# A change to a kernel

A Trainium2 kernel in Tile. Each change is traced through the code before it is run; then its result is given, and at the end why.

## The inputs

From the reference program:

~~~python
D_MODEL = 1024
BATCH = 1
SEQ = 512
DEPTH = 2
N_MIXERS = 4
DN_ALPHA = (2.0 * DEPTH) ** 0.25
DN_BETA = (8.0 * DEPTH) ** -0.25
LN_EPS = 1e-5
GDN_HEADS = 8
GDN_DK = D_MODEL // GDN_HEADS
GDN_DV = D_MODEL // GDN_HEADS
GDN_CONV = 4
GDN_CHUNK = 64
RET_HEADS = 4
RET_DK = D_MODEL // RET_HEADS
RET_DV = 2 * D_MODEL // RET_HEADS
RET_CHUNK = 128
RET_ROPE_BASE = 10000.0
GMLP_CHUNK = 128
GMLP_WIDTH = 2 * D_MODEL
GMLP_GROUPS = 8
SB_HEADS = 16
SB_DH = D_MODEL // SB_HEADS
SB_BLOCK = 128
FFN_HIDDEN = ((8 * D_MODEL // 3 + 255) // 256) * 256
FFN_CONV = 3
F32 = jnp.float32
DEPTH_2 = 1
HG_HEADS = 4
HG_HD = 128
HG_WIDTH = HG_HEADS * HG_HD
HG_CHUNK = 64
NSA_HEADS = 8
NSA_KV_HEADS = 2
NSA_HD = 64
NSA_GROUP = NSA_HEADS // NSA_KV_HEADS
NSA_WIDTH = NSA_HEADS * NSA_HD
NSA_KV_WIDTH = NSA_KV_HEADS * NSA_HD
N_BRANCH = 3
CMP_BLOCK = 32
CMP_STRIDE = 16
CMP_HIDDEN = 256
SLC_BLOCK = 64
SLC_TOPK = 16
SLC_Q_CHUNK = 64
WIN = 512
WIN_Q_BLOCK = 128
ROPE_DIM = NSA_HD // 4
def setup_inputs(seed=0):
    out = dict(first_inputs(seed))
    for name, value in second_inputs(seed + 1).items():
        if name != "x":
            out[name + "_2"] = value
    return out
def setup_inputs(seed=0):
    import zlib
    import numpy as np
    out = dict(_drawn_inputs(seed))
    spreads = {}
    factors = {'cond_b': 8.0,
     'ada_b': 4.429,
     'ffn_conv_b': 8.0,
     'gdn_norm_w': 8.0,
     'norm1_g_2': 6.833,
     'hg_norm_g_2': 22.073,
     'q_norm_g_2': 93.804,
     'k_norm_g_2': 30.593,
     'pe_cmp_2': 200.0,
     'norm2_g_2': 20.198,
     'conv_b_2': 20.775}
    for name, (base, spread) in spreads.items():
        noise = np.random.default_rng([zlib.crc32(name.encode()), seed]).standard_normal(out[name].shape)
        drawn = base * np.exp(spread * noise) if base else spread * noise
        out[name] = __import__('jax').numpy.asarray(drawn.astype(out[name].dtype))
    for name, factor in factors.items():
        out[name] = (out[name] * factor).astype(out[name].dtype)
    return out
~~~

## The kernel

This version passes the check below. Parts that the changes do not touch are left out, as marked.

~~~python
import math
from contextlib import ExitStack
from itertools import chain
import numpy as np
import concourse.bass as bass
import concourse.tile as tile
from concourse import mybir
from concourse._compat import with_exitstack
import concourse._compat as _compat
def _warn_once_fixed(msg, *args, **kwargs):
    kwargs.pop("level", None)
_compat.warn_once_per_call_stack = _warn_once_fixed
# ... lines 13 to 22 left out
OP = mybir.AluOpType
AX = mybir.AxisListType
PSUM = bass.MemoryType.PSUM
P = 128
T = 512
D = 1024
# ... lines 29 to 52 left out
def shape_constants():
# ... lines 54 to 95 left out
    put("gam", g.reshape(P, 4 * T))
# ... lines 97 to 104 left out
def kernel_body(ctx: ExitStack, tc: tile.TileContext, a, out: bass.AP):
# ... lines 106 to 108 left out
    class Engine:
        def __init__(self, eng):
            self.eng, self.last = eng, None
        def __getattr__(self, name):
            f = getattr(self.eng, name)
            def call(*args, **kw):
                r = f(*args, **kw)
                if strict[0] and self.last is not None:
                    nosync(r, self.last)
                self.last = r
                return r
            return call
    V, A, G, PE = [Engine(e) for e in (nc.vector, nc.scalar, nc.gpsimd, nc.tensor)]
    def nosync(later, earlier):
        tc.add_manual_dep(later.ins, earlier.ins.name,
                          mybir.DependencyInfo(mybir.DependencyClass.NoSync, mybir.DependencyReason.DATA), reason="order")
    cpool = ctx.enter_context(tc.tile_pool(name="cpool", bufs=1))
    wpool = ctx.enter_context(tc.tile_pool(name="wpool", bufs=1))
# ... lines 127 to 133 stand in the diff
        name = SETS.get(func)
        if name is None:
            return A.activation(o, i, func, **kw)
        if table[0] != name:
            load = A.preload_act_table_set(name)
            for u in table[2]:
                nosync(load, u)
            table[:3] = [name, load, []]
        r = A.activation(o, i, func, **kw)
        nosync(r, table[1])
        table[2].append(r)
        return r
    UK = 2
    NA, NZ, NB, NT, NQ, NS = 48, 8, 3, 6, 10, 12
    def at(dt=F32, name="at"):
        return apool.tile([P, T], dt, name=name, tag="a", bufs=NA)
    def zt(dt=F32, name="zt"):
        return apool.tile([P, T], dt, name=name, tag="z", bufs=NZ)
    def bt(dt=F32, name="bt"):
        return apool.tile([P, 2, T], dt, name=name, tag="b", bufs=NB)
    def tt(name="tt"):
        return tpool.tile([P, T], F32, name=name, tag="t", bufs=NT)
    def qt(name="qt", dt=F32):
        return tpool.tile([P, P], dt, name=name, tag="q", bufs=NQ)
    def sm(name="sm", n=64):
        return tpool.tile([P, 64], F32, name=name, tag="s", bufs=NS)[:, :n]
    def mmp(name="mm"):
        return psum.tile([P, T], F32, name=name, tag="mm", bufs=4)
    def psp(name="ps"):
        return psum.tile([P, T], F32, name=name, tag="ps", bufs=4)
# ... lines 164 to 189 left out
    ones = cpool.tile([P, P], F32, name="ones")
# ... lines 191 to 202 left out
    for half, src in ((0, vec), (1, vecb)):
# ... lines 204 to 207 left out
    def col(name, k=0, n=1):
        o = VOFF[name] + k
        return vecT[:, o:o + n]
# ... lines 211 to 215 left out
    def wunit(src, k0, nk, c0):
        raw = ahead.pop((k0, c0)) if (k0, c0) in ahead else wload(src, k0, nk, c0)
        tick()
        return split_unit(raw, nk, 256)
    def split_unit(raw, nk, n):
        hi = wpool.tile([P, UK, 256], F32R, name="wh", tag="wh", bufs=3)[:, :nk, :n]
        lo = wpool.tile([P, UK, 256], F32R, name="wl", tag="wl", bufs=3)[:, :nk, :n]
# ... lines 223 to 226 left out
        PE.matmul(ps, w[0], h[0], start=first, stop=False)
        PE.matmul(ps, w[0], h[1], start=False, stop=False)
        pace[1] = PE.matmul(ps, w[1], h[0], start=False, stop=last)
# ... lines 230 to 236 left out
        for _ in dense_gen(*args, **kw):
            pass
    later = []
    def dense_gen(hs, src, groups, evac, feed=None, split_last=False, late_low=False, mid=None):
        if callable(hs):
            hs = hs()
        kt = len(hs) if feed is None else 8
        def products(k, cells):
# ... lines 245 to 251 left out
            for ps, hi, lo in cells:
                PE.matmul(ps, hi, h[0], start=k == 0, stop=False)
                PE.matmul(ps, lo, h[0], start=False, stop=False)
            for ps, hi, lo in cells:
                pace[1] = PE.matmul(ps, hi, h[1], start=False, stop=k == kt - 1)
        for gn, grp in enumerate(groups):
            pss = []
            for g in grp:
                pss.append([(mmp if len(pss) < 2 else psp)() for _ in range(2)])
            held = []
            for k0 in range(0, kt, UK):
                nk = min(UK, kt - k0)
                if len(hs) <= k0:
                    feed(k0)
                us = [wunit(src, k0, nk, g[0]) for g in grp]
                if split_last and gn == len(groups) - 1 and k0 >= kt - 2 * UK:
                    held += [(k0 + k, us[0][0][:, k], us[0][1][:, k]) for k in range(nk)]
                    continue
                for k in range(nk):
                    products(k0 + k, [(pss[gi][n], hi[:, k, n * P:n * P + P], lo[:, k, n * P:n * P + P])
                                      for gi, (hi, lo) in enumerate(us) for n in range(2)])
# ... lines 273 to 277 left out
            if held:
                for n in range(2):
                    for k, hi, lo in held:
                        products(k, [(pss[0][n], hi[:, n * P:n * P + P], lo[:, n * P:n * P + P])])
                    while later:
                        later.pop(0)[1]()
                    for f in evac(grp[0][1] * 2 + n, pss[0][n]) or []:
                        f()
                yield
# ... lines 287 to 313 stand in the diff
        f = tt("hf")
        V.tensor_scalar(f, src, ca, cb, op0=OP.mult, op1=OP.add)
        act(hi, src, AF.Identity, bias=cb, scale=ca)
        table[3] = V.tensor_sub(lo, f, hi)
        return hi, lo
    def feed_split(hs, k0, src, ca, cb):
        if k0:
            for j in (k0, k0 + 1):
                hs.append(affine_split(src(j), ca(j), cb(j)))
            return
        his, los, fs = [at(F32R, "hh") for _ in range(2)], [at(F32R, "hl") for _ in range(2)], [tt("hf") for _ in range(2)]
        was, strict[0] = strict[0], True
        x0 = src(0)
        table[4] = V.tensor_scalar(his[0], x0, ca(0), cb(0), op0=OP.mult, op1=OP.add)
        act(fs[0], x0, AF.Identity, bias=cb(0), scale=ca(0))
        x1 = src(1)
        act(his[1], x1, AF.Identity, bias=cb(1), scale=ca(1))
        V.tensor_sub(los[0], fs[0], his[0])
        V.tensor_scalar(fs[1], x1, ca(1), cb(1), op0=OP.mult, op1=OP.add)
        table[3] = V.tensor_sub(los[1], fs[1], his[1])
        strict[0] = was
        hs += list(zip(his, los))
    def rsqrt_newton(dst, y0, v, eps, tmp):
        V.scalar_tensor_tensor(tmp, y0, -0.5, y0, op0=OP.mult, op1=OP.mult)
        V.scalar_tensor_tensor(tmp, v, eps, tmp, op0=OP.add, op1=OP.mult)
        V.scalar_tensor_tensor(dst, tmp, 1.5, y0, op0=OP.add, op1=OP.mult)
    X = cpool.tile([P, 8, T], F32, name="X")
    ecol = cpool.tile([P, 8], F32, name="ecol")
    e2col = cpool.tile([P, 8], F32, name="e2col")
    act(e2col, col("c_2", 0, 8), AF.Silu)
    mod = [cpool.tile([P, 48], F32, name=f"mod{l}") for l in range(3)]
    def rows_to_cols(ps, nblk, dst, bias, nq=4):
# ... lines 346 to 424 left out
    jobs, late, adps, cnt, pace = [], [], {}, [0], [1, None]
    def paced(ins):
        if pace[1] is not None:
            tc.add_manual_dep(ins.ins, pace[1].ins.name,
                              mybir.DependencyInfo(mybir.DependencyClass.NoSync, mybir.DependencyReason.DATA),
                              reason="pace")
# ... lines 431 to 436 left out
    def ada_step():
# ... lines 438 to 442 left out
        if len(late) > 1 or (late and not jobs):
            (w, e, m, bname, n, k0, acc), aw = late.pop(0)
            if k0 == 0:
                acc.append(wpool.tile([P, T], F32, name="adacc", tag="adacc", bufs=2))
                paced(V.tensor_scalar(acc[0], aw[:, 0], e[:, 0:1], None, op0=OP.mult))
            else:
                V.scalar_tensor_tensor(acc[0], aw[:, 0], e[:, k0:k0 + 1], acc[0], op0=OP.mult, op1=OP.add)
            V.scalar_tensor_tensor(acc[0], aw[:, 1], e[:, k0 + 1:k0 + 2], acc[0], op0=OP.mult, op1=OP.add)
            if k0 == 6:
                q, v = n % 2, n // 2
                if q == 0:
                    adps[0] = psp("pad")
                ps = adps[0]
                PE.matmul(ps[64 * q:64 * q + 64], ones[:, :64], acc[0], start=True, stop=True,
                          tile_position=(0, 64 * q))
                if q == 1:
                    rows_to_cols(ps, 4, m[:, v * 8:(v + 1) * 8], col(bname, v * 8, 8), 2)
    def tick():
        cnt[0] += 1
        if cnt[0] % pace[0] == 0:
            ada_step()
    def ada_finish():
        while jobs or late:
            ada_step()
    def out_x():
        for i in range(4):
            for hf in range(2):
                po = psp("po")
                for k in range(4):
                    PE.transpose(po[:, k * P:(k + 1) * P], X[:, hf * 4 + k, i * P:(i + 1) * P], ident)
                ob = tt("ob")
                if hf:
                    V.tensor_copy(ob, po)
                else:
                    act(ob, po, AF.Copy)
# ... lines 478 to 484 stand in the diff
            sq = s2 if j == 0 else tt("sq")
            act(sq, X[:, j], AF.Square)
            return sq
        def shift():
            pm = psp("pm")
            PE.matmul(pm, ones, s1, start=True, stop=True)
            act(m0, pm, AF.Copy, scale=1.0 / 512)
            for i in range(8):
                V.tensor_sub(X[:, i], X[:, i], m0)
        def squares():
# ... lines 495 to 500 stand in the diff
            p1, p2 = st["p"] = psp("p1"), psp("p2")
            PE.matmul(p1, ones, s1, start=True, stop=False)
            PE.matmul(p2, ones, s2, start=True, stop=False)
        def evac(j, ps):
            V.scalar_tensor_tensor(X[:, j], ps, gcol[:, j:j + 1], X[:, j], op0=OP.mult, op1=OP.add)
            if j == 1:
                G.tensor_tensor(s1, X[:, 0], X[:, 1], op=OP.add)
            elif j in (2, 3, 4, 5):
                G.tensor_tensor(s1, s1, X[:, j], op=OP.add)
# ... lines 510 to 523 stand in the diff
        act(d2, p1, AF.Square, scale=1.0 / D)
        act(dl, p1, AF.Copy, scale=1.0 / D)
        var = tt("var")
        V.scalar_tensor_tensor(var, p2, 1.0 / D, d2, op0=OP.mult, op1=OP.subtract)
        y0 = tt("y0")
        act(y0, var, AF.Ln, bias=eps_l)
        act(y0, y0, AF.Exp, scale=-0.5)
        for j in range(8):
            if j < 2:
                V.tensor_sub(X[:, j], X[:, j], dl)
# ... lines 534 to 539 stand in the diff
        V.tensor_scalar(g1, mod[l][:, s * 8:s * 8 + 8], 1.0 / ALPHA, 1.0 / ALPHA, op0=OP.mult, op1=OP.add)
        return g1
# ... lines 542 to 566 stand in the diff
            if k0 == 6:
                affine()
        return hs, feed
    def conv(ps, dst, taps, bias=None):
        K = len(taps)
        if bias is None:
            act(dst, ps, AF.Identity, scale=taps[K - 1])
        else:
            act(dst, ps, AF.Identity, scale=taps[K - 1], bias=bias)
# ... lines 576 to 582 stand in the diff
            j = tag % 64
            def g0():
                gate[j] = tt("fgate")
                conv(ps, gate[j], [col("ffn_conv_w", l * 66 + t_ * 22 + j) for t_ in range(3)],
                     col("ffn_conv_b", l * 22 + j))
            def u1():
                if 8 <= j < 14:
                    if j % 2 == 0:
                        hidb[0] = bt(F32R, "ulb")
                    hl = hidb[0][:, j % 2]
                else:
                    hl = (zt if j >= 14 else at)(F32R, "ul")
                hid[j] = split(gate[j], (at, lambda *_: hl), ("uh", "ul"))
            if tag < 64:
                return [g0, lambda: act(gate[j], gate[j], AF.Silu)]
            return [lambda: V.tensor_mul(gate[j], gate[j], ps), u1]
        groups = [[(0, 0), (FF, 32)]]
        for g in range(1, 11):
# ... lines 601 to 607 stand in the diff
        ssq = cpool.tile([P, 64], F32, name="ssq")
        def taps(j):
            return [col("gdn_conv_w", t_ * 24 + j) for t_ in range(4)]
        def transposed(src):
            pt = psp("ptr")
            for c in range(4):
                PE.transpose(pt[:, c * P:(c + 1) * P], src[:, c * P:(c + 1) * P], ident)
            return pt
        def ev(tag, ps):
# ... lines 617 to 631 left out
            def s2():
# ... lines 633 to 643 left out
        dense_fm(hs, w, [[(1024, 0), (1280, 1), (1536, 2)], [(1792, 3)]], ev, feed, mid=mid)
        pab = mmp("pab")
        for k0 in range(0, 8, 4):
# ... lines 647 to 650 left out
            hi, lo = split_unit(abw.rearrange("p k n -> p (k n)").rearrange("p (a b) -> p a b", a=2), 2, 256)
            hi, lo = [x.rearrange("p a b -> p (a b)").rearrange("p (k n) -> p k n", k=4) for x in (hi, lo)]
# ... lines 653 to 660 left out
        u, e1, sp = tt("abu"), tt("abe"), tt("abs")
# ... lines 662 to 672 left out
        cc = cpool.tile([P, 10, 32], F32, name="gdncols")
# ... lines 674 to 688 left out
        def l2norm(o):
# ... lines 690 to 692 left out
            y0, tm = sm("y0", 32), sm("tm", 32)
# ... lines 694 to 705 left out
        for i, v in enumerate((row1, gc)):
            hi = rc[:, 32 * i:32 * i + 32]
# ... lines 708 to 716 left out
        def decayed(h, lhs, rhs, roff, dst):
            pk = psp("pk")
            pr = psp("pr")
# ... lines 720 to 723 left out
            PE.matmul(pr.rearrange("p (c t) -> p c t", c=4), dsel[:, u:u + 1].to_broadcast([P, P]), rt, start=False, stop=True)
            for c in range(4):
                cs = slice(c * P, c * P + P)
                PE.matmul(pk[:, cs], lhs[:, cs], rhs[:, cs], start=True, stop=True)
            for c in range(4):
                j = h * 4 + c
                cs = slice(c * P, c * P + P)
                act(arg[:, cs], pr[:, cs], AF.Exp, bias=ngc[:, j:j + 1])
                V.scalar_tensor_tensor(dst[:, cs], pk[:, cs], rk[:, j:j + 1], arg[:, cs], op0=OP.mult, op1=OP.mult)
        U = {}
        diag = bt(name="diag").rearrange("p a (b c) -> p (a b) c", c=32)
        for h in range(8):
# ... lines 736 to 738 left out
            for b in range(4):
                bs = slice(32 * b, 32 * b + 32)
                if b % 2:
                    V.tensor_copy(diag[bs, 4 * h:4 * h + 4, :], u3[bs, :, bs])
                else:
                    act(diag[bs, 4 * h:4 * h + 4, :], u3[bs, :, bs], AF.Copy)
                G.memset(u3[bs, :, bs], 0.0)
        blk = bt(name="blk").rearrange("p a (b c) -> p (a b) c", c=32)
        V.transpose(blk, diag.rearrange("p h t -> p t h"))
        dv = bt(name="dinv").rearrange("p a (b c) -> p (a b) c", c=32)
        tmp = bt(name="dtmp").rearrange("p a (b c) -> p (a b) c", c=32)
        V.memset(dv, 0.0)
        V.memset(dv.rearrange("p a b -> p (a b)")[:, 0:1024:33], 1.0)
        for s in range(31):
            n, m = 31 - s, s + 1
            x_ = tmp.rearrange("p a b -> p (a b)")[:, :n * m].rearrange("p (a b) -> p a b", b=m)
            G.tensor_tensor(x_, blk[:, s + 1:, s].unsqueeze(2).to_broadcast([P, n, m]),
# ... lines 756 to 766 stand in the diff
        VT = {}
        def four(f, lhs, rhs):
            pq = psp("pq")
            for c in range(4):
                cs = slice(c * P, c * P + P)
                PE.matmul(pq[:, cs], lhs[:, cs], rhs[:, cs], start=True, stop=True)
            return f(pq)
        def acopy(pq):
            o = tt("tb")
            act(o, pq, AF.Copy)
# ... lines 777 to 781 left out
        for h in range(8):
            db = dbd[h % 2]
            for b in range(4):
                bs = slice(32 * b, 32 * b + 32)
                V.tensor_copy(db[bs, :, bs], dcm[bs, 4 * h:4 * h + 4, :])
# ... lines 787 to 795 left out
        ada_jobs(a["ada_w"][0], ecol, mod[0], "ada_b0", range(2, 5))
# ... lines 797 to 803 left out
        S = [Sg[:, h * P:(h + 1) * P] for h in range(8)]
# ... lines 805 to 842 left out
        def step(c, h):
            cs, j, h0 = slice(c * P, c * P + P), h * 4 + c, h // 4 * 4
            d = {}
            def s0():
# ... lines 847 to 858 left out
                p1, p2 = mmp("sc1"), psp("sc2")
# ... lines 860 to 876 left out
            def s2():
# ... lines 878 to 910 left out
    def retention(hs, feed):
# ... lines 912 to 920 left out
        def ev_qk(j, ps):
# ... lines 922 to 924 left out
            p1, p2 = held.pop(j - 1), held.pop(j)
            d1, d2 = at(name="rq1"), at(name="rq2")
            m2, m4 = tt("m2"), tt("m4")
            V.tensor_mul(d1, p1, rot[:, 0])
            V.tensor_mul(m2, p2, rot[:, 1])
            G.tensor_tensor(d1, d1, m2, op=OP.subtract)
            V.tensor_mul(d2, p1, rot[:, 1])
            V.tensor_mul(m4, p2, rot[:, 0])
            G.tensor_tensor(d2, d2, m4, op=OP.add)
# ... lines 934 to 937 left out
        dense_fm(hs, w, [order[:2]] + [[o] for o in order[2:]], ev_qk, feed, late_low=True)
        AT = {}
        for h in range(4):
            tiles = [at(name="AT") for _ in range(2)]
            half = at(name="AT2") if h % 2 == 0 else half
            place = {0: tiles[0], 1: tiles[1][:, :384], 3: tiles[1][:, 384:], 2: half[:, (h % 2) * 256:(h % 2) * 256 + 256]}
            for j in range(4):
                n = T - j * P
                ps = psp("rsc")
# ... lines 947 to 951 left out
        vv = {}
        def ev_v(cc):
            def f(i, ps):
                h, hf = cc // 2, cc % 2
                if hf == 0:
                    vv[i, h] = at(name="rv")
# ... lines 958 to 964 stand in the diff
            gate[j] = zt(name="rg") if j < 8 else at(name="rg") if j < 14 else spare[:, j - 14]
            act(gate[j], ps, AF.Silu)
        dense_fm(hs, w, [[(4096 + g * 256, g)] for g in range(8)], ev_g)
        res = []
        for h in range(4):
            o = []
            st, mv, rsd, tm = sm("bst", 24), sm("bmv", 8), sm("brs", 4), sm("btm", 4)
            for i in range(4):
                po = psp("rpo")
# ... lines 974 to 978 left out
                act(oi, po, AF.Copy)
                o.append(oi)
            act(rsd, mv[:, 1:8:2], AF.Ln, bias=eps_r)
            act(rsd, rsd, AF.Exp, scale=-0.5)
            rsqrt_newton(rsd, rsd, mv[:, 1:8:2], eps_r, tm)
            for i in range(4):
                V.tensor_scalar(o[i], o[i], mv[:, 2 * i:2 * i + 1], rsd[:, i:i + 1], op0=OP.subtract, op1=OP.mult)
            for d in range(4):
                pt = psp("rpt")
                for i in range(4):
                    PE.transpose(pt[:, i * P:(i + 1) * P], o[i][:, d * P:(d + 1) * P], ident)
                g = gate[4 * h + d]
# ... lines 991 to 1005 stand in the diff
        act(y0, y0, AF.Exp, scale=-0.5)
        rsqrt_newton(y0, y0, var, eps_r, tm)
        hs = []
        def row(j):
            t_ = tt("xr")
            r = V.tensor_mul(t_, X[:, j], y0)
            if j > 1:
                nosync(r, table[4])
            return t_
# ... lines 1015 to 1020 stand in the diff
            V.scalar_tensor_tensor(X[:, j], ps, mod[2][:, gi * 8 + j:gi * 8 + j + 1], X[:, j],
                                   op0=OP.mult, op1=OP.add)
            if squares is None:
                return
            sq = s2 if j == 0 else tt("sq")
            act(sq, X[:, j], AF.Square)
            if 0 < j < 6:
                V.tensor_add(s2, s2, sq)
            if j == 5:
                squares.append(psp("prms"))
                later.append([1, lambda: PE.matmul(squares[0], ones, s2, start=True, stop=False)])
            if j > 5:
                PE.matmul(squares[0], ones, sq, start=False, stop=j == 7)
        return dense_gen(hs, src, [[(g * 256, g)] for g in range(4)], evac, split_last=squares is not None)
    def residual2(*args):
        for _ in residual_gen(*args):
            pass
    def ffn2(hs, feed):
        gate, hid, hidb = {}, {}, {}
        def taps(j):
            return [col("conv_w_2", t_ * 44 + j) for t_ in range(3)], col("conv_b_2", j)
        def ev(tag, ps):
# ... lines 1043 to 1047 left out
            def u2():
                if 8 <= j < 14:
                    if j % 2 == 0:
                        hidb[0] = bt(F32R, "ulb")
                    hl = hidb[0][:, j % 2]
                else:
                    hl = (zt if j >= 14 else at)(F32R, "ul")
# ... lines 1055 to 1075 left out
        V.tensor_scalar(rn, rn, magic, None, op0=OP.subtract)
# ... lines 1077 to 1082 left out
        V.tensor_scalar(rn, rc, math.pi, None, op0=OP.is_gt)
# ... lines 1084 to 1093 left out
        V.tensor_scalar(gq, gq, 0.125, None, op0=OP.mult)
# ... lines 1095 to 1097 left out
        paced(V.tensor_tensor(ltm, l0, l1, op=OP.max))
# ... lines 1099 to 1108 left out
    def mixer2(hs, feed):
# ... lines 1110 to 1114 left out
        def ev_h(tag, ps):
            kind, h = tag // 8, tag % 8
            if kind == 0:
# ... lines 1118 to 1127 left out
                def s2():
# ... lines 1129 to 1144 left out
        def ev_kv(br):
            def f(i, ps):
                if br == 0:
                    K[i] = at(name="nK")
                    VV[i] = zt(name="nV")[:, :260].rearrange("p (b g d) -> p b g d", b=2, g=2)
                    V.memset(VV[i][:, :, :, 64:65], 1.0)
                act(K[i][:, br * P:(br + 1) * P], ps[:, :P], AF.Copy)
                if br == 0:
                    act(K[i][:, 384:], ps[:, P:], AF.Copy)
                else:
                    act(VV[i][:, br - 1, :, 0:64], ps[:, P:].rearrange("p (g d) -> p g d", g=2), AF.Copy)
                if br == 2:
                    sq = tt("nsq")
                    G.tensor_tensor(sq[:, :384], K[i][:, :384], K[i][:, :384], op=OP.mult)
                    V.tensor_reduce(ssk[:, i * 6:i * 6 + 6], sq[:, :384].rearrange("p (n d) -> p n d", d=64),
                                    axis=AX.X, op=OP.add)
            return f
        def ev_q(hf):
            def f(i, ps):
                if hf == 0:
                    Q[i] = at(name="nQ")
                act(Q[i][:, hf * 256:(hf + 1) * 256], ps, AF.Copy)
                if hf == 1:
                    sq = tt("nsq")
                    G.tensor_tensor(sq, Q[i], Q[i], op=OP.mult)
                    V.tensor_reduce(ssq_[:, i * 8:i * 8 + 8], sq.rearrange("p (n d) -> p n d", d=64),
                                    axis=AX.X, op=OP.add)
            return f
        def nsa_norm(ss, r_):
            n = ss.shape[1]
            V.tensor_scalar(ss, ss, 1.0 / 64, None, op0=OP.mult)
            act(r_, ss, AF.Ln, bias=eps_r)
            act(r_, r_, AF.Exp, scale=-0.5)
            rsqrt_newton(r_, r_, ss, eps_r, sm("ntm", n))
        def rope(x3, n, i):
            cb = rc[:, i, :].unsqueeze(1).to_broadcast([P, n, 8])
            sb = rs[:, i, :].unsqueeze(1).to_broadcast([P, n, 8])
            ts = [sm("rp%d" % u)[:, :n * 8].rearrange("p (n d) -> p n d", d=8) for u in range(4)]
            V.tensor_tensor(ts[0], x3[:, :, 0:8], cb, op=OP.mult)
            V.tensor_tensor(ts[1], x3[:, :, 8:16], sb, op=OP.mult)
            V.tensor_tensor(ts[2], x3[:, :, 8:16], cb, op=OP.mult)
# ... lines 1186 to 1195 stand in the diff
                "p a b -> p (a b)").rearrange("p (k n) -> p k n", k=4)
            V.memset(gw, 0.0)
            SP.dma_start(gw[:, :, :24], rows(w[k0 * P:(k0 + 4) * P, 3328:3352]))
            hi, lo = split_unit(gw.rearrange("p k n -> p (k n)").rearrange("p (a b) -> p a b", a=2), 2, 256)
            hi, lo = [x.rearrange("p a b -> p (a b)").rearrange("p (k n) -> p k n", k=4) for x in (hi, lo)]
            for k in range(4):
                mm3(pg, (hi[:, k], lo[:, k]), hs[k0 + k], k0 + k == 0, k0 + k == 7)
        gz, ge = tt("ngz"), tt("nge")
        act(gz[:32], pg[:32], AF.Copy)
        dense_fm(hs, w, [[(512, 0), (768, 1)]], ev_h)
        V.scalar_tensor_tensor(ge[:32], gz[:32], -1.0, gz[:32], op0=OP.mult, op1=OP.min)
        act(ge[:32], ge[:32], AF.Exp)
        act(ge[:32], ge[:32], AF.Ln, bias=1.0)
        V.scalar_tensor_tensor(ge[:32], gz[:32], 0.0, ge[:32], op0=OP.min, op1=OP.subtract)
        act(ge[:32], ge[:32], AF.Exp)
        pgt = psp("pgt")
        for i in range(4):
            PE.transpose(pgt[:, i * 32:i * 32 + 32], ge[:32, i * P:(i + 1) * P], ident[:32, :32])
        gates = qt("gates").rearrange("p (i n) -> p i n", i=4)
# ... lines 1215 to 1217 left out
        bsel = qt("bsel").rearrange("p (b d) -> p b d", b=2)
        V.memset(bsel, 0.0)
        for br in range(2):
            V.memset(bsel[:, br, 2 + 2 * br:4 + 2 * br], 1.0)
        KT1 = [wpool.tile([P, 2, T], F32R, name="KT1", tag="adaw", bufs=2) for _ in range(2)]
        KT2 = [bt(F32R, "KT2") for _ in range(2)]
        xk = [[at(name="xcmp").rearrange("p (l n) -> p l n", n=64) for _ in range(2)] for _ in range(2)]
        yts = []
        for kv in range(2):
            yts.append(at(name="ycmp"))
        for i in range(4):
# ... lines 1229 to 1239 left out
            pc_ = psp("pcmp")
# ... lines 1241 to 1256 left out
            for src, dst in ((kh, KT1), (kl, KT2)):
                pk = psp("pkt")
                for n in range(4):
                    PE.transpose(pk[:, n * P:(n + 1) * P], src[:, n * P:(n + 1) * P], ident)
                for br in range(2):
                    o = dst[br][:, :, i * P:(i + 1) * P]
                    ps3 = pk[:, br * 256:br * 256 + 256].rearrange("p (g s) -> p g s", g=2)
                    if br:
                        V.tensor_copy(o, ps3)
                    else:
                        act(o, ps3, AF.Copy)
# ... lines 1268 to 1270 left out
        for i in range(4):
# ... lines 1272 to 1275 left out
            for g in range(2):
# ... lines 1277 to 1279 left out
                act(qv[:, :, 0, :], s3, AF.Copy)
                V.tensor_tensor(qv[:, :, 1, :], s3, qv[:, :, 0, :], op=OP.subtract)
                pq = psp("pqT")
                for n in range(4):
                    PE.transpose(pq[:, n * P:(n + 1) * P], qs[:, n * P:(n + 1) * P], ident)
                QT1[i, g] = at(F32R, "QT1")
                act(QT1[i, g], pq, AF.Copy)
        def ev_hi(hf):
            def f(i, ps):
                if hf == 0:
                    hv[i] = at(name="hv")
# ... lines 1291 to 1297 stand in the diff
        def compress():
            nonlocal kc
            for kv in range(2):
                for g in range(2):
                    y = yts[kv][:, g * 256:(g + 1) * 256]
                    for half in range(2):
                        o = xk[kv][half][:, :, g * 32:g * 32 + 31]
                        yy = y[:, half * 8:half * 8 + 248].rearrange("p (n l) -> p l n", l=8)
                        V.tensor_tensor(o, yy, col("pe_cmp_2", kv * 16 + half * 8, 8).unsqueeze(2).to_broadcast([P, 8, 31]),
                                        op=OP.add)
                        V.memset(xk[kv][half][:, :, g * 32 + 31:g * 32 + 32], 0.0)
            yield
            pw = psp("pw1")
            for k0 in range(0, 16, 2):
                raw = []
                for kv in range(2):
                    raw.append(wpool.tile([P, UK, 256], F32, name="wr", tag="wr", bufs=4))
# ... lines 1315 to 1320 left out
            hid = tt("chid")
            act(hid[:, :256], pw[:, :256], AF.Silu)
            yield
            ph = psp("pch")
            for k in range(2):
                PE.transpose(ph[:, k * P:(k + 1) * P], hid[:, k * P:(k + 1) * P], ident)
# ... lines 1327 to 1329 left out
            for kv in range(2):
                w2.append(wpool.tile([P, UK, 256], F32, name="wr", tag="wr", bufs=4)[:, :, :128].rearrange(
# ... lines 1332 to 1352 left out
        def hgrn_head(h):
# ... lines 1354 to 1358 left out
            def job(l):
# ... lines 1360 to 1362 left out
                def s0():
                    x = d[l] = tt("hx")
                    b2 = b.rearrange("p (n w) -> p n w", w=2 * m)
# ... lines 1366 to 1372 left out
                def s2():
# ... lines 1374 to 1386 left out
            def state():
# ... lines 1388 to 1397 left out
                def s2():
# ... lines 1399 to 1406 left out
                def s4():
# ... lines 1408 to 1411 left out
                    S = d["S"] = at(name="hS")
# ... lines 1413 to 1482 left out
        def score_stream():
            for turn, (g, i) in enumerate(turns):
# ... lines 1485 to 1504 left out
                pc_ = mmp("nsc")
# ... lines 1506 to 1537 left out
        def item(g, i, b, j, den, setup):
# ... lines 1539 to 1573 left out
            def s2():
# ... lines 1575 to 1588 left out
        def gather(g):
            for kt in range(2):
# ... lines 1591 to 1594 left out
                hi, lo = at(F32R, "nhi"), at(F32R, "nlo")
# ... lines 1596 to 1619 left out
        for n_, _ in enumerate(compress()):
            next(hd, None)
        side = chain(hd, residual_gen(lambda: [hout[h] for h in range(4)], a["w_out_2"][0], 2))
        for _ in attention(score):
            next(side, None)
        for _ in side:
# ... lines 1626 to 1628 left out
    hs = []
    def feed(k0):
        if k0 == 0:
            first_sum(0)
            first_x(0)
            first_rows(0, hs)
# ... lines 1635 to 1644 left out
    hs = gdn(hs, feed, mid)
    y0 = residual_norm(hs, a["gdn_w_out"], gain_cols(0, 2))
    ada_finish()
    hf = after_norm(y0, 0, 0, 0, 4, 3)
    pace[0] = 3
    ada_jobs(a["ada_w"][0], ecol, mod[0], "ada_b0", range(5, 6))
    ada_jobs(a["ada_w"][1], ecol, mod[1], "ada_b1", range(2))
    y0 = ffn(0, *hf)
    ada_finish()
    hf = after_norm(y0, 0, 1, 1, 1, 0)
    ada_jobs(a["ada_w"][1], ecol, mod[1], "ada_b1", range(2, 6))
    ada_jobs(a["w_ada_2"][0], e2col, mod[2], "b_ada_2", range(6))
    hs = retention(*hf)
# ... lines 1658 to 1667 stand in the diff
    out_x()
_USED = ["x", "cond_w", "ada_w", "ffn_up", "ffn_down", "gdn_w_in", "gdn_a_log", "gdn_dt_bias", "gdn_w_out",
         "ret_w_in", "ret_w_out", "positions_2", "w_ada_2", "w_in_2", "q_norm_g_2", "k_norm_g_2",
         "w_cmp1_2", "w_cmp2_2", "w_out_2", "w_up_2", "w_down_2"]
def build(inputs):
    import concourse.bacc as _bacc
    import concourse.tile as _tile
# ... lines 1675 to 1677 left out
    for name, k in VEC:
        v = np.asarray(inputs["ada_b"])[int(name[-1])] if name in ("ada_b0", "ada_b1") else np.asarray(inputs[name])
        parts.append(v.reshape(k, P))
    parts.append(np.zeros((VROWS - sum(k for _, k in VEC), P), np.float32))
# ... lines 1682 to 1687 left out
    out = nc.dram_tensor("out_0_dram", (1, T, D), F32, kind="ExternalOutput").ap()
# ... lines 1689 to 1696 left out
~~~

## The check

Each version is built for the chip and then run in the instruction-level simulator with its race detector on. The run must end, and the outputs must be finite and agree with the reference within bounds. A version can fail by a data race, a semaphore race, a deadlock, NaN or inf, wrong values, a read of memory that it has not written, or a refusal by the build. The simulator fills memory that was never written with NaN and refuses most reads of bytes that still belong to an earlier tile. Tile gives a tile its slot at its first write; tiles of one tag take their slots in the order in which the code first writes them, while other ready work may be reordered; a deadlock over slots is found when the kernel is built.

## Change 1, to the kernel above

~~~diff
--- before.py
+++ after.py
@@ -127,7 +127,7 @@
     apool = ctx.enter_context(tc.tile_pool(name="apool", bufs=1))
     tpool = ctx.enter_context(tc.tile_pool(name="tpool", bufs=1))
     psum = ctx.enter_context(tc.tile_pool(name="psum", bufs=1, space=PSUM))
-    table = [None, None, [], None, None]
+    table = [None, None, [], None, None, None]
     SETS = {AF.Exp: "natural_log_exp_and_others", AF.Ln: "natural_log_exp_and_others", AF.Silu: "silu_and_others",
             AF.Sin: "silu_and_others"}
     def act(o, i, func, **kw):
@@ -287,27 +287,30 @@
                 continue
             for _ in skew([evac(g[1] * 2 + n, pss[gi][n]) or [] for gi, g in enumerate(grp) for n in range(2)]):
                 pass
-    def dense_tm(hs, src, c0, evac, feed=None):
+    def dense_tm(hs, src, cols, evac, feed=None):
         kt = len(hs) if feed is None else 8
-        ps = [psum.tile([P, T], F32, name="mmt", tag="mm", bufs=4)[:, :256] for _ in range(4)]
+        ps = [psum.tile([P, T], F32, name="mmt", tag="mm", bufs=4) for _ in range(4)]
         for k0 in range(0, kt, UK):
             if len(hs) <= k0:
                 feed(k0)
-            hi, lo = wunit(src, k0, UK, c0)
+            us = [wunit(src, k0, UK, c0) for c0 in cols]
             for k in range(k0, k0 + UK):
-                for i in range(4):
-                    ts = slice(i * P, (i + 1) * P)
-                    hh, hl = hs[k][0][:, ts], hs[k][1][:, ts]
-                    PE.matmul(ps[i], hh, hi[:, k - k0], start=k == 0, stop=False)
-                    PE.matmul(ps[i], hh, lo[:, k - k0], start=False, stop=False)
-                    pace[1] = PE.matmul(ps[i], hl, hi[:, k - k0], start=False, stop=k == kt - 1)
+                for u, (hi, lo) in enumerate(us):
+                    for i in range(4):
+                        ts = slice(i * P, (i + 1) * P)
+                        o = ps[i][:, u * 256:u * 256 + 256]
+                        hh, hl = hs[k][0][:, ts], hs[k][1][:, ts]
+                        PE.matmul(o, hh, hi[:, k - k0], start=k + u == 0, stop=False)
+                        PE.matmul(o, hh, lo[:, k - k0], start=False, stop=False)
+                        pace[1] = PE.matmul(o, hl, hi[:, k - k0], start=False, stop=k == kt - 1)
         for i in range(4):
-            evac(i, ps[i])
+            for u in range(len(cols)):
+                evac[u](i, ps[i][:, u * 256:u * 256 + 256])
     def split(src, pool=None, names=("hh", "hl")):
         pool = pool or (at, at)
         hi, lo = pool[0](F32R, names[0]), pool[1](F32R, names[1])
         act(hi, src, AF.Copy)
-        V.tensor_sub(lo, src, hi)
+        table[5] = V.tensor_sub(lo, src, hi)
         return hi, lo
     def affine_split(src, ca, cb):
         hi, lo = at(F32R, "hh"), at(F32R, "hl")
@@ -478,7 +481,7 @@
                 SP.dma_start(out[0, i * P:(i + 1) * P, hf * T:(hf + 1) * T], ob)
     def plus1(dst, src):
         V.tensor_scalar(dst, src, 1.0, None, op0=OP.add)
-    def residual_norm(hs, src, gcol):
+    def residual_norm(hs, src, gcol, more=None):
         s1, s2, m0 = tt("s1"), tt("s2"), tt("m0")
         st = {}
         def square(j):
@@ -495,6 +498,8 @@
             V.scalar_tensor_tensor(s1, m0, -4.0, s1, op0=OP.mult, op1=OP.add)
             for i in range(4):
                 sq = square(i)
+                if more:
+                    more(i, sq)
                 if i:
                     V.tensor_add(s2, s2, sq)
         def sums():
@@ -510,14 +515,19 @@
             if j == 3:
                 later.append([1, shift])
                 later.append([2, squares])
+            if j < 4:
+                return
+            sq = square(j)
             if j in (4, 5):
-                V.tensor_add(s2, s2, square(j))
+                V.tensor_add(s2, s2, sq)
             if j == 5:
                 later.append([2, sums])
             if j > 5:
                 p1, p2 = st["p"]
                 PE.matmul(p1, ones, X[:, j], start=False, stop=j == 7)
-                PE.matmul(p2, ones, square(j), start=False, stop=j == 7)
+                PE.matmul(p2, ones, sq, start=False, stop=j == 7)
+            if more:
+                more(j, sq)
         dense_fm(hs, src, [[(g * 256, g)] for g in range(4)], evac, split_last=True)
         p1, p2 = st["p"]
         d2, dl = tt("d2"), tt("dl")
@@ -534,6 +544,8 @@
             else:
                 G.tensor_tensor(X[:, j], X[:, j], dl, op=OP.subtract)
         rsqrt_newton(y0, y0, var, eps_l, d2)
+        if more:
+            return y0, dl, p1
         return y0
     def gain_cols(l, s):
         g1 = sm("g1", 8)
@@ -542,25 +554,19 @@
     def after_norm(y0, l, which, ml, sc, sh):
         o = (2 * l + which) * 8
         g, b = col("ln_g", o, 8), col("ln_b", o, 8)
-        if ml is not None:
-            ca, cb = sm("ca", 8), sm("cb", 8)
-            V.scalar_tensor_tensor(ca, mod[ml][:, sc * 8:sc * 8 + 8], 1.0, g, op0=OP.add, op1=OP.mult)
-            V.scalar_tensor_tensor(cb, mod[ml][:, sc * 8:sc * 8 + 8], 1.0, b, op0=OP.add, op1=OP.mult)
-            V.tensor_add(cb, cb, mod[ml][:, sh * 8:sh * 8 + 8])
+        ca, cb = sm("ca", 8), sm("cb", 8)
+        V.scalar_tensor_tensor(ca, mod[ml][:, sc * 8:sc * 8 + 8], 1.0, g, op0=OP.add, op1=OP.mult)
+        V.scalar_tensor_tensor(cb, mod[ml][:, sc * 8:sc * 8 + 8], 1.0, b, op0=OP.add, op1=OP.mult)
+        V.tensor_add(cb, cb, mod[ml][:, sh * 8:sh * 8 + 8])
         def affine():
             for j in range(8):
                 r = act(X[:, j], X[:, j], AF.Identity, bias=b[:, j:j + 1], scale=g[:, j:j + 1])
-                if ml is not None:
-                    nosync(r, table[3])
+                nosync(r, table[3])
         def scaled(j):
             r = V.tensor_mul(X[:, j], X[:, j], y0)
             if j > 1:
                 nosync(r, table[4])
             return X[:, j]
-        if ml is None:
-            for j in range(8):
-                V.tensor_mul(X[:, j], X[:, j], y0)
-            return affine()
         hs = []
         def feed(k0):
             feed_split(hs, k0, scaled, lambda j: ca[:, j:j + 1], lambda j: cb[:, j:j + 1])
@@ -576,7 +582,7 @@
         for s in range(1, K):
             V.scalar_tensor_tensor(dst[:, s:], ps[:, :T - s], taps[K - 1 - s], dst[:, s:],
                                    op0=OP.mult, op1=OP.add)
-    def ffn(l, hs, feed):
+    def ffn(l, hs, feed, more=None):
         gate = {}
         hid, hidb = {}, {}
         def ev(tag, ps):
@@ -601,7 +607,7 @@
             groups += [[(g * 256, g)], [(FF + g * 256, 32 + g)]]
         dense_fm(hs, a["ffn_up"][l], groups, ev, feed, late_low=True)
         g2 = gain_cols(l, 5)
-        return residual_norm([hid[j] for j in range(22)], a["ffn_down"][l], g2)
+        return residual_norm([hid[j] for j in range(22)], a["ffn_down"][l], g2, more)
     def gdn(hs, feed, mid):
         w = a["gdn_w_in"]
         kT, qT, zT, vt = {}, {}, {}, {}
@@ -756,11 +762,11 @@
                             dv[:, s, :m].unsqueeze(1).to_broadcast([P, n, m]), op=OP.mult)
             G.tensor_tensor(dv[:, s + 1:, :m], dv[:, s + 1:, :m], x_, op=OP.subtract)
         dense_fm(hs, w, [[(g * 256, 8 + g)] for g in range(4)], ev)
-        dcm = bt(name="dcm").rearrange("p a (b c) -> p (a b) c", c=32)
-        paced(V.transpose(dcm.rearrange("p h u -> p u h"), dv.rearrange("p t u -> p u t")))
         l2norm(32)
         V.tensor_scalar(rq, rq, P ** -0.5, None, op0=OP.mult)
         dense_fm(hs, w, [[(2048 + g * 256, 16 + g)] for g in range(4)], ev)
+        dcm = bt(name="dcm").rearrange("p a (b c) -> p (a b) c", c=32)
+        paced(V.transpose(dcm.rearrange("p h u -> p u h"), dv.rearrange("p t u -> p u t")))
         dbt = bt(name="dbd")
         G.memset(dbt, 0.0)
         dbd = [dbt[:, i].rearrange("p (c t) -> p c t", c=4) for i in range(2)]
@@ -958,7 +964,7 @@
                 act(vv[i, h][:, hf * 256:hf * 256 + 256], ps, AF.Copy)
             return f
         for cc in range(8):
-            dense_tm(hs, w, 2048 + cc * 256, ev_v(cc))
+            dense_tm(hs, w, [2048 + cc * 256], [ev_v(cc)])
         gate = {}
         spare = bt(name="rgb")
         def ev_g(j, ps):
@@ -991,15 +997,9 @@
                 V.tensor_mul(g, g, pt)
                 res.append(split(g))
         return res
-    def rms_split(gname, sc, sh, pr=None):
+    def rms_split(gname, sc, sh, pr):
         ca = sm("ca", 8)
         V.scalar_tensor_tensor(ca, mod[2][:, sc * 8:sc * 8 + 8], 1.0, col(gname, 0, 8), op0=OP.add, op1=OP.mult)
-        if pr is None:
-            pr = psp("prms")
-            for j in range(8):
-                sq = tt("sq")
-                act(sq, X[:, j], AF.Square)
-                PE.matmul(pr, ones, sq, start=j == 0, stop=j == 7)
         var, y0, tm = tt("var"), tt("y0"), tt("tm")
         act(var, pr, AF.Copy, scale=1.0 / D)
         act(y0, pr, AF.Ln, bias=eps_r, scale=1.0 / D)
@@ -1015,6 +1015,71 @@
         def feed(k0):
             feed_split(hs, k0, row, lambda j: ca[:, j:j + 1], lambda j: mod[2][:, sh * 8 + j:sh * 8 + j + 1])
         return hs, feed
+    def norm_norm():
+        g, b = col("ln_g", 24, 8), col("ln_b", 24, 8)
+        cs_ = qt("nncols")[:, :64].rearrange("p (a b) -> p a b", a=8)
+        g2, gb, b2, ca, gca, bca = [cs_[:, i] for i in range(6)]
+        tot, sc_ = cs_[:, 6], cs_[:, 7]
+        V.tensor_mul(g2, g, g)
+        V.tensor_mul(gb, g, b)
+        V.tensor_mul(b2, b, b)
+        for i, x in enumerate((g2, gb, b2)):
+            V.tensor_reduce(tot[:, i:i + 1], x, axis=AX.X, op=OP.add)
+        pc_ = psp("pnn")
+        PE.matmul(pc_[:, :3], ones, tot[:, :3], start=True, stop=True)
+        for i, f in enumerate((1.0 / D, -2.0 / D, 1.0 / D)):
+            V.tensor_scalar(sc_[:, i:i + 1], pc_[:, i:i + 1], f, None, op0=OP.mult)
+        V.tensor_scalar(sc_[:, 3:4], sc_[:, 2:3], 1e-6, None, op0=OP.add)
+        V.scalar_tensor_tensor(ca, mod[2][:, 8:16], 1.0, col("norm1_g_2", 0, 8), op0=OP.add, op1=OP.mult)
+        V.tensor_mul(gca, ca, g)
+        V.tensor_mul(bca, ca, b)
+        S = [at(name="nn%d" % i) for i in range(3)]
+        p = []
+        def more(j, sq):
+            for i, (x, w) in enumerate(((sq, g2), (X[:, j], g2), (X[:, j], gb))):
+                if j == 0:
+                    V.tensor_scalar(S[i], x, w[:, :1], None, op0=OP.mult)
+                else:
+                    V.scalar_tensor_tensor(S[i], x, w[:, j:j + 1], S[i], op0=OP.mult, op1=OP.add)
+            if j == 7:
+                for i in range(3):
+                    p.append(mmp("pn"))
+                    PE.matmul(p[i], ones, S[i], start=True, stop=True)
+        def finish(y0, dl, p1):
+            e1, e2 = S[0], S[1]
+            act(e1, p1, AF.Copy, scale=sc_[:, 0:1])
+            act(e2, p1, AF.Copy, scale=sc_[:, 1:2])
+            V.scalar_tensor_tensor(e1, p[1], -2.0, e1, op0=OP.mult, op1=OP.add)
+            V.tensor_mul(e1, e1, dl)
+            V.tensor_add(e1, e1, p[0])
+            V.scalar_tensor_tensor(e2, p[2], 2.0, e2, op0=OP.mult, op1=OP.add)
+            v, y1 = S[2], tt("y1")
+            V.tensor_mul(v, e1, y0)
+            V.tensor_add(v, v, e2)
+            V.scalar_tensor_tensor(v, v, 1.0 / D, y0, op0=OP.mult, op1=OP.mult)
+            act(y1, v, AF.Ln, bias=sc_[:, 3:4])
+            act(y1, y1, AF.Exp, scale=-0.5)
+            rsqrt_newton(y1, y1, v, sc_[:, 3:4], e2)
+            yy = e1
+            V.tensor_mul(yy, y0, y1)
+            hs = []
+            def row(j, f):
+                c = tt("nc")
+                act(c, y1, AF.Identity, bias=mod[2][:, j:j + 1], scale=bca[:, j:j + 1])
+                r = V.tensor_mul(f, X[:, j], yy)
+                V.scalar_tensor_tensor(f, f, gca[:, j:j + 1], c, op0=OP.mult, op1=OP.add)
+                return r
+            def feed(k0):
+                for j in (k0, k0 + 1):
+                    f = tt("hf")
+                    row(j, f)
+                    hs.append(split(f))
+                if k0 == 6:
+                    for j in range(8):
+                        nosync(G.tensor_tensor(X[:, j], X[:, j], y0, op=OP.mult), table[5])
+                        act(X[:, j], X[:, j], AF.Identity, bias=b[:, j:j + 1], scale=g[:, j:j + 1])
+            return hs, feed
+        return more, finish
     def residual_gen(hs, src, gi, squares=None):
         s2 = tt("s2") if squares is not None else None
         def evac(j, ps):
@@ -1186,10 +1251,10 @@
             V.tensor_tensor(ts[3], x3[:, :, 0:8], sb, op=OP.mult)
             V.tensor_sub(x3[:, :, 0:8], ts[0], ts[1])
             V.tensor_add(x3[:, :, 8:16], ts[2], ts[3])
-        for br in range(3):
-            dense_tm(hs, w, 2560 + br * 256, ev_kv(br), feed)
+        dense_tm(hs, w, [2560, 2816], [ev_kv(0), ev_kv(1)], feed)
+        dense_tm(hs, w, [3072], [ev_kv(2)])
         for hf in range(2):
-            dense_tm(hs, w, 2048 + hf * 256, ev_q(hf))
+            dense_tm(hs, w, [2048 + hf * 256], [ev_q(hf)])
         pg = mmp("png")
         for k0 in range(0, 8, 4):
             gw = wpool.tile([P, UK, 256], F32, name="wr", tag="wr", bufs=4).rearrange(
@@ -1291,7 +1356,7 @@
                 act(hv[i][:, hf * 256:hf * 256 + 256], ps, AF.Copy)
             return f
         for hf in range(2):
-            dense_tm(hs, w, 1024 + hf * 256, ev_hi(hf))
+            dense_tm(hs, w, [1024 + hf * 256], [ev_hi(hf)])
         dense_fm(hs, w, [[(1536, 8)], [(1792, 9)]], ev_h)
         kc = []
         vcm = at(name="vcm")[:, :130].rearrange("p (g d) -> p g d", g=2)
@@ -1658,10 +1723,9 @@
     y0 = residual_norm(hs, a["ret_w_out"], gain_cols(1, 2))
     hf = after_norm(y0, 1, 0, 1, 4, 3)
     tables = small_tables()
-    y0 = ffn(1, *hf)
-    ada_finish()
-    after_norm(y0, 1, 1, None, 0, 0)
-    hs = mixer2(*rms_split("norm1_g_2", 1, 0))
+    more, finish = norm_norm()
+    ys = ffn(1, *hf, more)
+    hs = mixer2(*finish(*ys))
     squares = []
     residual2(hs, a["w_out_2"][0, T:], 2, squares)
     ffn2(*rms_split("norm2_g_2", 4, 3, squares[0]))
~~~

### Trace

1. Hunks in order, without judgement.
- `table` gains slot 5, an order handle.
- `dense_tm` takes lists `cols` and `evac`. Its four "mm" tiles become full [P,512], and each column unit takes 256 columns of a bank. `start=k + u == 0`.
- `split` stores its subtract in `table[5]`.
- `residual_norm` gains `more`, called with (j, sq). It then returns `y0, dl, p1`.
- `after_norm` loses its `ml is None` path; `ffn` passes `more` on.
- `gdn`: the allocation of `dcm` (tag "b") and its transpose move after a second `dense_fm`.
- Retention and the `hf` loops get list arguments only. `rms_split` now requires `pr`.
- `norm_norm` is new: one "q" tile, one "ps" bank, three "a" tiles for `S` and two more for each `split` in its `feed`, three "mm" banks, some "t" tiles. It reads `mod[2]`.
- `mixer2`: branches 0 and 1 share one `dense_tm` call.
- Main: `norm_norm()` comes before `ffn(1, ...)`. The `ada_finish()` after that ffn is gone.

2. `dense_tm` with two units: does the second half of a bank start cleanly? At k=0,u=0 the matmul on `ps[i][:, 0:256]` has start=True, which by the Trainium skill's PSUM page clears the written bits of the whole 2 KiB bank on the quadrants written. At k=0,u=1 start is False on columns 256 to 511. Their bits are clear, so the product overwrites and sets them. At k=1 both halves add. At k=7 the last matmul of each half has stop=True. The u=0 loop covers all four i before u=1 starts, and that page has matmuls completing in program order. With one unit, `k + u` is k as before. Closed, as to the start.

3. Do two weight units fit? `us` calls `wunit` twice per k0, holding two "wh" and two "wl" out of bufs=3, with "wr" at 4. The next trip's second unit reuses a slot whose matmuls come earlier in the code. In evac, `ev_kv(0)` creates `K[i]` and `VV[i]` before `ev_kv(1)` writes into them for the same i. Branch 2 runs afterwards and squares `K[i][:, :384]`, all three parts by then written. Closed.

4. `residual_norm` order: `squares` calls `square(0)`, which is `s2` itself, then `more(0, s2)` reads it before `s2` takes later additions. For j=4 and 5, `more` reads `sq` after `s2` has added it, and `sq` is a separate tile. X is mean-shifted by `shift` before `squares`. The shift subtracts over all `X[:, i]`, and later evacs add onto that. Consistent.

5. "mm" slots at j=7: `split_last` leaves two "mm" tiles for the last group, and `more(7, ...)` asks for three `mmp("pn")` out of four. The j=6 bank is read by its own evac; the j=7 bank is read by the `V.scalar_tensor_tensor` ahead of `more`. So no "pn" waits on a later read. `finish` reads p[0] to p[2] before `dense_tm` writes its four banks. No cycle.

6. "a" slots in ffn(1)'s down projection: 22 highs, 8 lows (j<8) and 3 `S` tiles make 33 of 48. The moved `dcm` has three "b" slots. `diag` and `blk` are last read before or inside the solve loop and `dv` is read by the transpose, so a slot is available. Closed.

7. Who writes `mod[2][:, 8:16]` before `V.scalar_tensor_tensor(ca, mod[2][:, 8:16], 1.0, col("norm1_g_2", 0, 8), ...)`? That line is in the body of `norm_norm`, not in `finish`, so it is issued at the call, ahead of `ffn(1, ...)`. The writer is `rows_to_cols(ps, 4, m[:, v * 8:(v + 1) * 8], ...)` in `ada_step`, with v=1 and m=mod[2]. Before the change, the read came after `ada_finish()`.

8. Jobs per v: `k0` takes 0, 2, 4, 6 (the `k0 == 6` test ends a column group), and `q, v = n % 2, n // 2` gives two n per v. That is 8 jobs per v. After the last `ada_finish()` before retention, the calls queue mod[1] `range(2, 6)`, 32 jobs, then mod[2] `range(6)`, 48 jobs. mod[2] v=1 therefore needs 32 + 8 + 8 = 48 jobs consumed. The body of `ada_jobs` is left out; the count takes jobs in queued order.

9. Steps before the call: `tick` runs once per `wunit` and steps when `cnt[0] % pace[0] == 0`, with `pace[0] = 3`. In retention, queries and keys have 2048 columns, 8 units by 4 k0 trips = 32. Values: 8 by 4 = 32. Gates: 8 by 4 = 32. `ret_w_out` has 16 k tiles: 4 groups by 8 trips = 32. Total 128 ticks, thus 42 or 43 steps.

10. Can one step consume more than one job? The printed branch is `if len(late) > 1 or (late and not jobs):` with one `late.pop(0)`, so at most one per call. The first step also leaves a job waiting. About 41 or 42 are consumed at the call: the 32 for mod[1], 8 for mod[2] v=0 and one or two for v=1, n=2. Its n=3 half, and hence `rows_to_cols` for columns 8 to 15, has not been issued.

11. Cross-check of the rate: ffn(1) adds 22 units by 4 = 88 ticks and 4 by 11 = 44 ticks, giving 260 in all and 86 or 87 steps. The 80 jobs end inside the down projection, which agrees with dropping `ada_finish()` after it. That covers `finish`, which reads `mod[2][:, j:j + 1]`, but not the earlier read of columns 8 to 15. Parts of `retention` and `small_tables` are left out; no printed line there drains the jobs.

12. Consequence: Tile follows the code's order, so the later write is a write after this read and cannot supply it. `mod` tiles come from `cpool` as separately named tiles, and no printed line fills mod[2] in advance. Columns 8 to 15 hold the simulator's NaN fill. `ca` becomes NaN, then `gca` and `bca`. In `row`, `scale=bca` and the multiply by `gca` carry it into every `hs` tile of mixer2. The bytes belong to mod[2] itself, not to an earlier tile, so the refusal for stale tiles is not the natural report.

13. Remaining: `act(e1, p1, AF.Copy, scale=sc_[:, 0:1])` gives Copy a [P,1] scale. The ScalarE page allows per-partition pointer scales in general, and the Trainium skill does not say whether Copy is an exception. `p[1]` is the only PSUM tensor input of its VectorE op, and the new GpSimd work touches SBUF only.

14. Weighing: the early read of `mod[2][:, 8:16]` misses its writer by six or so steps, and no schedule changes that, because program order fixes the dependency. The Copy scale is only a possibility. The forecast is NaN from the first arithmetic on those columns, with a reported unwritten read as the nearest alternative.

Verdict before the run: it produces NaN or inf (chance of passing: 10 in 100).

### Result

The version read memory that it had not written, or went out of bounds.

~~~text
RuntimeError: Attempt to read data for sbuf tensor mod2_119 (id: 27) accessed memory that's uninitialized
~~~

## Why change 1 failed

Another version passed the same check. Against the failing version:

~~~diff
--- before.py
+++ after.py
@@ -302,7 +302,7 @@
                         hh, hl = hs[k][0][:, ts], hs[k][1][:, ts]
                         PE.matmul(o, hh, hi[:, k - k0], start=k + u == 0, stop=False)
                         PE.matmul(o, hh, lo[:, k - k0], start=False, stop=False)
-                        pace[1] = PE.matmul(o, hl, hi[:, k - k0], start=False, stop=k == kt - 1)
+                        pace[1] = PE.matmul(o, hl, hi[:, k - k0], start=False, stop=k == kt - 1 and u == len(us) - 1)
         for i in range(4):
             for u in range(len(cols)):
                 evac[u](i, ps[i][:, u * 256:u * 256 + 256])
@@ -1030,12 +1030,14 @@
         for i, f in enumerate((1.0 / D, -2.0 / D, 1.0 / D)):
             V.tensor_scalar(sc_[:, i:i + 1], pc_[:, i:i + 1], f, None, op0=OP.mult)
         V.tensor_scalar(sc_[:, 3:4], sc_[:, 2:3], 1e-6, None, op0=OP.add)
-        V.scalar_tensor_tensor(ca, mod[2][:, 8:16], 1.0, col("norm1_g_2", 0, 8), op0=OP.add, op1=OP.mult)
-        V.tensor_mul(gca, ca, g)
-        V.tensor_mul(bca, ca, b)
         S = [at(name="nn%d" % i) for i in range(3)]
         p = []
         def more(j, sq):
+            if j == 4:
+                ada_finish()
+                V.scalar_tensor_tensor(ca, mod[2][:, 8:16], 1.0, col("norm1_g_2", 0, 8), op0=OP.add, op1=OP.mult)
+                V.tensor_mul(gca, ca, g)
+                V.tensor_mul(bca, ca, b)
             for i, (x, w) in enumerate(((sq, g2), (X[:, j], g2), (X[:, j], gb))):
                 if j == 0:
                     V.tensor_scalar(S[i], x, w[:, :1], None, op0=OP.mult)
~~~

`norm_norm()` is called in the main body before `ys = ffn(1, *hf, more)`, and its body at once issues `V.scalar_tensor_tensor(ca, mod[2][:, 8:16], 1.0, ...)`. Those columns are written only when `ada_step` reaches v=1, n=3, `k0 == 6` of `mod[2]` and calls `rows_to_cols`. The queue holds 32 `mod[1]` jobs, then 8 for v=0 and 8 for v=1 of `mod[2]`, so 48 must be consumed. Retention and `ret_w_out` give 128 ticks; at `pace[0] = 3` that is 42 or 43 steps, and the first consumes nothing. About 41 or 42 jobs are done. The read precedes its writer in program order, so Tile can only make the later write wait for the read. The message names tile `mod2_119`; this is the first read of `mod[2]` in the order of the printed code, and the one that the repair moves.

In the old kernel the read came in `rms_split`, after `ffn(1, ...)`, whose ticks had by then run the jobs, and after `ada_finish()`. The repair moves the `ca`, `gca` and `bca` lines into `more` at `j == 4`, after `ada_finish()`: a cure, since the writers now come first in the code. Its other differing line, the `stop` flag in `dense_tm`, touches no read of `mod[2]`.

The rule comes from the code's order and the message. A chip would be harmed (not run): the code gives the multiply whatever those bytes hold.

The trace in hindsight. The cause was right, but the predicted outcome was not: the run ended on the refused read, before any NaN was reported. Steps 7 to 10 decided it, and their recount holds: 128 ticks, 42 or 43 steps, 48 jobs needed.

Step 12 is false in "`ca` becomes NaN, then `gca` and `bca`": the simulator refused the read of the uninitialized `mod2` tile itself. Its "the refusal for stale tiles is not the natural report" missed that refusal of never-written bytes. Step 14 repeats this in "NaN from the first arithmetic on those columns".

Steps 8, 10 and 11 rested on the left-out body of `ada_jobs`, the left-out head of `ada_step` and left-out parts of `retention`; the result supports them. Step 13's `Copy` scale doubt stands in the passing version too, which passed the check; a chip was not run.

To carry over. When a change moves a read of a tile filled by background jobs ahead of a call that drains them, count the jobs consumed by that point in program order. Bytes never written can be reported as a refused read before NaN spreads.
